# A change to a kernel

A Trainium2 kernel in raw Bass. Each change is traced through the code before it is run; then its result is given, and at the end why.

## The inputs

From the reference program:

~~~python
D_MODEL = 1024
BATCH = 1
SEQ = 256
DEPTH = 1
GLA_HEADS = 4
GLA_DK = D_MODEL // 8
GLA_DV = D_MODEL // 4
GLA_LOWRANK = 16
GLA_GATE_NORM = 16.0
GLA_CHUNK = 64
MOBA_HEADS = 8
MOBA_HD = D_MODEL // 8
MOBA_BLOCK = 256
MOBA_TOPK = 3
MOBA_Q_CHUNK = 16
ROPE_THETA = 500000.0
ROPE_DIM = MOBA_HD // 4
PEER_HEADS = 8
PEER_NKEYS = 128
PEER_N_EXPERTS = PEER_NKEYS * PEER_NKEYS
PEER_DKEY = 256
PEER_TOPK = 16
PEER_TOKEN_CHUNK = 128
DEEPNORM_ALPHA = (2.0 * DEPTH) ** 0.25
DEEPNORM_BETA = (8.0 * DEPTH) ** -0.25
LN_EPS = 1e-5
RMS_EPS = 1e-6
NEG_INF = -1e30
GLA_QK_W = GLA_HEADS * GLA_DK
GLA_V_W = GLA_HEADS * GLA_DV
MOBA_W = MOBA_HEADS * MOBA_HD
IN_SPLITS = (GLA_QK_W, GLA_QK_W, GLA_V_W, GLA_V_W, GLA_LOWRANK, MOBA_W, MOBA_W, MOBA_W, D_MODEL, D_MODEL)
IN_IS_VALUE = (False, False, True, False, False, False, False, True, False, False)
IN_WIDTH = sum(IN_SPLITS)
IN_SPLIT_POINTS = tuple(int(v) for v in np.cumsum(IN_SPLITS)[:-1])
def setup_inputs(seed: int = 0) -> dict:
    key = jax.random.key(seed)
    ks = jax.random.split(key, 16)
    f32 = jnp.float32
    def nrm(k, shape, s):
        return jax.random.normal(k, shape, f32) * s
    col_scale = jnp.concatenate([jnp.full((w,), DEEPNORM_BETA if is_v else 1.0, f32)
                                 for w, is_v in zip(IN_SPLITS, IN_IS_VALUE)])
    return {
        "x": nrm(ks[0], (BATCH, SEQ, D_MODEL), 1.0),
        "w_in": nrm(ks[1], (DEPTH, D_MODEL, IN_WIDTH), D_MODEL ** -0.5) * col_scale,
        "gla_w_decay": nrm(ks[2], (DEPTH, GLA_LOWRANK, GLA_QK_W), GLA_LOWRANK ** -0.5),
        "gla_b_decay": nrm(ks[3], (DEPTH, GLA_QK_W), 0.1),
        "gla_norm_g": 1.0 + nrm(ks[4], (DEPTH, GLA_DV), 0.02),
        "w_out": nrm(ks[5], (DEPTH, D_MODEL, D_MODEL), D_MODEL ** -0.5 * DEEPNORM_BETA),
        "ln1_g": 1.0 + nrm(ks[6], (DEPTH, D_MODEL), 0.02),
        "ln1_b": nrm(ks[7], (DEPTH, D_MODEL), 0.02),
        "peer_w_q": nrm(ks[8], (DEPTH, D_MODEL, PEER_HEADS * PEER_DKEY), D_MODEL ** -0.5),
        "peer_sub_keys": nrm(ks[9], (DEPTH, 2, PEER_NKEYS, PEER_DKEY // 2), (PEER_DKEY // 2) ** -0.5),
        "peer_u": nrm(ks[10], (DEPTH, PEER_N_EXPERTS, D_MODEL), D_MODEL ** -0.5),
        "peer_v": nrm(ks[11], (DEPTH, PEER_N_EXPERTS, D_MODEL), DEEPNORM_BETA),
        "ln2_g": 1.0 + nrm(ks[12], (DEPTH, D_MODEL), 0.02),
        "ln2_b": nrm(ks[13], (DEPTH, D_MODEL), 0.02),
    }
def setup_inputs(seed=0):
    import zlib
    import numpy as np
    out = dict(_drawn_inputs(seed))
    spreads = {}
    factors = {'gla_norm_g': 3.701, 'ln2_g': 2.89, 'ln2_b': 2.747}
    for name, (base, spread) in spreads.items():
        noise = np.random.default_rng([zlib.crc32(name.encode()), seed]).standard_normal(out[name].shape)
        drawn = base * np.exp(spread * noise) if base else spread * noise
        out[name] = __import__('jax').numpy.asarray(drawn.astype(out[name].dtype))
    for name, factor in factors.items():
        out[name] = (out[name] * factor).astype(out[name].dtype)
    return out
~~~

## The kernel

This version passes the check below. Parts that the changes do not touch are left out, as marked.

~~~python
import numpy as np
import concourse.bass as bass
from concourse import mybir
from concourse.alu_op_type import AluOpType as ALU
F32 = mybir.dt.float32
F32R = mybir.dt.float32r
BF16 = mybir.dt.bfloat16
U32 = mybir.dt.uint32
ACT = mybir.ActivationFunctionType
AX = mybir.AxisListType
P = 128
SEQ, D = 256, 1024
NT = SEQ // P
KC = D // P
W = 1024
NS = 4
AHEAD = NS - 1
# ... lines 18 to 23 left out
PH, NK, TOPK = 8, 128, 16
# ... lines 25 to 27 left out
CW = 512
# ... lines 29 to 39 left out
TILES_IN = NCHUNK * 4
TILES_OUT = D // P
TILES_Q = PH * 2
TILES_U = NK
TILES_V = NK
T_OUT = TILES_IN
T_Q = T_OUT + TILES_OUT
T_U = T_Q + TILES_Q
T_V = T_U + TILES_U
# ... lines 49 to 60 left out
BLK = 8
HOTS = 2
GB = 4
# ... lines 64 to 66 left out
class Tile:
    def __init__(self, first, i=None, per=0):
        self.first, self.i, self.per = first, i, per
        self.slot = first % NS
    def plus(self, n):
        return Tile(self.first + n, self.i, self.per)
    def number(self, add=0):
        return self.first + add if self.i is None else self.i * self.per + (self.first + add)
    def round(self, times=1, add=0):
        r = self.first // NS * times + add
        return r if self.i is None else self.i * (self.per // NS * times) + r
class Chain:
    def __init__(self, eng, sem, spare):
        self.eng, self.sem, self.spare = eng, sem, spare
# ... lines 81 to 90 left out
    def wait(self):
        if self.i is None:
            self.eng.wait_ge(self.sem, self.n)
        else:
            hold(self.eng, self.sem, self.i * self.per + self.n, self.spare)
# ... lines 96 to 101 left out
def hold(eng, sem, value, spare):
    eng.wait_ge(sem, value)
    eng.sem_inc(spare, 1)
def layer(nc, x, xT, w_lr, w_tiles_in, w_tiles_out, w_tiles_q, w_tiles_u, w_tiles_v, w_decay,
# ... lines 106 to 108 left out
    def place(name, shape, dt=F32, alias=None):
        size = int(np.prod(shape[1:])) * (2 if dt is BF16 else 4)
        offset = at[0] if alias is None else alias
        t = nc.alloc_sbuf_tensor_at(name, shape, dt, offset=offset)
        if alias is None:
            at[0] += (size + 31) // 32 * 32
        return t
    ring_at = at[0]
    raw = place("raw", [P, NS, W])
    wlo = place("wlo", [P, NS, W], F32R, alias=ring_at)
    whi = place("whi", [P, NS, W], F32R)
    act_at = at[0]
    ahi = place("ahi", [P, KC, SEQ], F32R)
    alo = place("alo", [P, KC, SEQ], F32R)
    hot_size = BLK * P * 4
    hot_i = [place(f"hot_i{b}", [P, BLK, P], alias=act_at + b * hot_size) for b in range(2)]
    hot_j = [place(f"hot_j{b}", [P, BLK, P], alias=act_at + (2 + b) * hot_size) for b in range(2)]
    xt = place("xt", [P, NT, D])
    ident = place("ident", [P, P])
    keys = place("keys", [P, 2, NK])
# ... lines 129 to 166 left out
    assert at[0] <= nc.sbuf_usable_end, at[0]
    at[0] = work_at
    H = place("H", [P, NK, SEQ])
    SC = NK - 2 * PH
    tail_at = at[0]
    sel = place("sel", [P, 3, NT * P])
# ... lines 173 to 178 stand in the diff
    hot_at = at[0]
    qs = place("qs", [P, 2, SEQ])
    s_cur = place("s_cur", [P, 2, NK])
    s_cut = place("s_cut", [P, 2, NK])
    top = place("top", [P, 2, TOPK])
    topi = place("topi", [P, 2, TOPK], U32)
# ... lines 185 to 192 left out
    raw_ij = [place(f"raw_ij{b}", [P, 2, P, BLK], BF16, alias=hot_at + b * hot_size) for b in range(HOTS)]
# ... lines 194 to 196 left out
    hhi = place("hhi", [P, NS, SEQ], F32R)
    hlo = place("hlo", [P, NS, SEQ], F32R)
# ... lines 199 to 201 left out
    ps = nc.alloc_psum_tensor("ps", [P, 8, CW], F32)
    HID = (2, 3, 4, 5)
    Y_BANKS = (4, 5, 2, 3)
    DS_BANKS = ((4, 5), (6, 7), (4, 5))
    OUTB = (6, 7, 0, 1)
    names = ("raw_full0 raw_full1 raw_full2 raw_full3 in_xT0 in_xT1 in_xT2 in_xT3 in_lr in_x in_small in_ln1 in_ln2 hi_ready "
             "lo_ready_dve lo_ready_pool tiles_used evac_act evac_dve consts act_split_hi "
             "act_split_lo lr_done lr_copied z_done z_read roped mo_tp mo_qk mo_s mo_max mo_exp "
# ... lines 210 to 216 stand in the diff
        pass
    raw_full = [S[f"raw_full{n}"] for n in range(NS)]
    in_xT = [S[f"in_xT{n}"] for n in range(NS)]
    block = nc.Block()
    block.__enter__()
    def spare_hold(e, sem, value):
        hold(e, sem, value, S["spare"])
    @block.sync
    def _(sp):
        def load(tile, src, wait=True):
            if wait:
                sp.wait_ge(S["tiles_used"], tile.number(1 - NS))
            sp.dma_start(raw[:, tile.slot, :], src).then_inc(raw_full[tile.slot], 16)
        for k in range(NS):
# ... lines 231 to 237 left out
        for first, n, src, skip in ((0, TILES_IN, w_tiles_in, 1), (T_OUT, TILES_OUT, w_tiles_out, 0),
                                    (T_Q, TILES_Q, w_tiles_q, 0), (T_U, TILES_U, w_tiles_u, 0),
                                    (T_V, TILES_V, w_tiles_v, 0)):
            with sp.Fori(skip, n // NS) as i:
                for k in range(NS):
                    load(Tile(first + k, i, NS), src[bass.ds(i * NS + k, 1), :, :].rearrange("a p n -> p (a n)"))
        for t, ready in enumerate(("out_ready0", "out_ready")):
            for half in range(2):
                cols = slice(half * CW, (half + 1) * CW)
# ... lines 247 to 250 left out
    def _(pool):
        own = Chain(pool, S["pool_own"], S["spare"])
        def split_lo(tile):
            pool.wait_ge(S["hi_ready"], tile.number(1))
            pool.tensor_tensor(wlo[:, tile.slot, DVE_COLS:], raw[:, tile.slot, DVE_COLS:],
                               whi[:, tile.slot, DVE_COLS:].bitcast(F32), ALU.subtract)\
                .then_inc(S["lo_ready_pool"], 1)
        for m in range(AHEAD):
            split_lo(Tile(m))
# ... lines 260 to 276 left out
        pool.sem_inc(S["consts"], 1)
        for m in range(4):
            split_lo(Tile(m + AHEAD))
# ... lines 280 to 282 left out
        with pool.Fori(1, LOOPED - 2) as i:
            for k in range(4):
                split_lo(Tile(k, i, 4).plus(AHEAD))
        def rope():
            pool.wait_ge(S["in_small"], 96)
            for t in range(NT):
# ... lines 289 to 293 left out
                for n, (a, b) in enumerate(((x1, c), (x2, sn), (x1, sn), (x2, c))):
                    own.step(pool.tensor_tensor(rope_t[:, n, :, :], a, b, ALU.mult))
# ... lines 296 to 298 left out
                own.step(pool.tensor_tensor(x1, rope_t[:, 0, :, :], rope_t[:, 1, :, :], ALU.subtract))
# ... lines 300 to 302 left out
        for m in range(4 * (LOOPED - 2), 4 * LOOPED):
            split_lo(Tile(m + AHEAD))
            next(stretches, None)
        pool.sem_inc(S["roped"], 1)
        def ln_bias(b, done):
            for half in range(2):
                cols = slice(half * CW, (half + 1) * CW)
                pool.tensor_tensor(xt[:, 0, cols], xt[:, 0, cols], b[:, cols], ALU.add).then_inc(S[done], 1)
        for m in range(4 * LOOPED, T_Q - AHEAD):
            split_lo(Tile(m + AHEAD))
            for t in range(NT):
                if m == TIMES_NORM[t]:
                    pool.wait_ge(S["gates_f"], 1)
                    r = proj[:, t, AT["r_a"]:AT["r_a"] + D].rearrange("p (h v) -> p h v", v=GDV)
                    pool.tensor_tensor(r, r, gnorm[:, None, :].to_broadcast([P, GH, GDV]), ALU.mult)\
                        .then_inc(S["gates_p"], 1)
                if m == TIMES_GATE_B[t]:
# ... lines 320 to 322 left out
                    pool.tensor_tensor(yb, yb, proj[:, t, AT["gate_b"]:AT["gate_b"] + D], ALU.mult)\
                        .then_inc(S["gates_p"], 1)
        for k in range(AHEAD):
            tile = Tile(T_Q + k)
            pool.wait_ge(S["hi_ready"], tile.number(1))
            pool.tensor_tensor(wlo[:, tile.slot, :], raw[:, tile.slot, :], whi[:, tile.slot, :].bitcast(F32),
                               ALU.subtract).then_inc(S["lo_ready_pool"], 1)
            if k == 0:
                pool.wait_ge(S["in_ln1"], 32)
                pool.wait_ge(S["ln_times_g"], 1)
                ln_bias(b1b, "ln_done0")
        for m in range(T_Q, T_Q + 4):
# ... lines 335 to 343 stand in the diff
                if n >= HOTS:
                    pool.wait_ge(S["g_done"], n + 1 - HOTS)
                g = gateT[:, n * BLK:n * BLK + POOL_TOKS]
            else:
                pool.wait_ge(S["hot_ready"], i * GB + (b + 1))
                spare_hold(pool, S["g_done"], i * GB + (b + 1 - HOTS))
                g = gateT[:, bass.ds(i * (GB * BLK) + b * BLK, POOL_TOKS)]
            pool.tensor_tensor(hot_j[b % HOTS][:, 0:POOL_TOKS, :],
# ... lines 352 to 365 stand in the diff
            for k in range(NS):
                split_lo(Tile(T_V + k, i, NS).plus(AHEAD))
        split_lo(Tile(T_END - 1))
        pool.wait_ge(S["in_ln2"], 32)
        pool.wait_ge(S["ln_scaled"], 2)
        own.do(pool.tensor_tensor(xt[:, 0, :], xt[:, 0, :], g2b[:, :], ALU.mult))
        ln_bias(b2b, "out_ready0")
    @block.scalar
    def _(act):
        own = Chain(act, S["act_own"], S["spare"])
        def split_hi(tile):
            act.wait_ge(raw_full[tile.slot], tile.round(16, 16))
            act.activation(whi[:, tile.slot, :], raw[:, tile.slot, :], ACT.Copy)\
                .then_inc(S["hi_ready"], 1)
        def evac(c, bank, dst, reg):
            if reg:
                spare_hold(act, S["tiles_used"], c)
            else:
                act.wait_ge(S["tiles_used"], c)
            act.activation(dst, ps[:, bank, :], ACT.Copy).then_inc(S["evac_act"], 1)
        for k in range(NS):
            act.wait_ge(in_xT[k], 16)
            act.activation(ahi[:, 2 * k:2 * k + 2, :], xraw[:, 2 * k:2 * k + 2, :], ACT.Copy)\
                .then_inc(S["act_split_hi"], 1)
            if k < AHEAD:
                split_hi(Tile(k))
        for k in range(8):
            split_hi(Tile(k + AHEAD))
            if k % 4 == 3:
                evac(k + 1, 2 * (k // 4), proj[:, 0, k // 4 * CW:(k // 4 + 1) * CW], False)
            if k == 4:
                act.wait_ge(S["lr_done"], 1)
                act.activation(lrT[:, :], ps[0:GLR, 4, 0:SEQ], ACT.Copy).then_inc(S["lr_copied"], 1)
        with act.Fori(1, LOOPED // 2) as i:
            for k in range(8):
                tile = Tile(k, i, 8)
                split_hi(tile.plus(AHEAD))
                if k % 4 == 3:
                    evac(tile.number(1), 2 * (k // 4), proj[:, 0, bass.ds((i * 2 + k // 4) * CW, CW)], True)
        act.wait_ge(S["z_read"], 1)
        z, l = gla[0][:, :, :, :], gla[1][:, :, :, :]
        own.do(act.activation(l, z, ACT.Abs))
        own.do(act.activation(l, l, ACT.Exp, scale=-1.0))
        act.activation(l, l, ACT.Ln, bias=1.0).then_inc(S["gl_l"], 1)
# ... lines 410 to 415 stand in the diff
                act.activation(proj[:, t, AT["gate_a"] + CW:AT["gate_a"] + D], ps[:, 2 + t, :], ACT.Sigmoid)\
                    .then_inc(S["gate_a_ready"], 1)
        for m in range(4 * LOOPED, T_OUT):
            c, q = divmod(m, 4)
            h = head_at("exp", m)
            if h is not None:
# ... lines 422 to 427 left out
            if h is not None:
                act.wait_ge(S["mo_tp"], h + 1)
                act.activation(qk[:, h % 2, :], ps[:, 4, :], ACT.Copy).then_inc(S["mo_qk"], 1)
            if m == SILU:
# ... lines 432 to 435 left out
                act.sem_inc(S["gates_f"], 1)
            if m == GLA_COPIES:
                act.wait_ge(S["gl_mm"], 1)
                for t in range(NT):
                    act.activation(ksT[:, t, :, :].rearrange("p h d -> p (h d)"), ps[:, 4 + t, :], ACT.Copy)\
                        .then_inc(S["gl_ks"], 1)
            if m == GATE_B:
# ... lines 443 to 446 left out
                act.sem_inc(S["gates_f"], 1)
            for t in range(NT):
                if m == GLA_SSQ[t]:
# ... lines 450 to 453 left out
                    act.sem_inc(S["gl_ssq"], 1)
                if m == GLA_SQRT[t]:
                    act.wait_ge(S["gl_var"], t + 1)
                    act.activation(rrms[:, t * GH:(t + 1) * GH], ssq[:, t * GH:(t + 1) * GH], ACT.Sqrt)\
                        .then_inc(S["gl_sqrt"], 1)
            if m == GATE_A:
                act.wait_ge(S["tiles_used"], T_OUT - 4)
                act.activation(proj[:, :, AT["gate_a"]:AT["gate_a"] + CW], ps[:, 0:2, :], ACT.Sigmoid)\
# ... lines 462 to 467 stand in the diff
            if q == 3 and c == LOOPED + 1:
                act.wait_ge(S["gl_sum"], 1)
                own.do(act.activation(gla[1][:, :, :, :], gla[0][:, :, :, :], ACT.Exp,
                                      scale=-1.0 / GATE_NORM))
                own.step(act.activation(gla[0][:, :, :, :], gla[0][:, :, :, :], ACT.Exp,
                                        scale=1.0 / GATE_NORM))
# ... lines 474 to 477 left out
                               scale=1.0 / GATE_NORM).then_inc(S["gl_exp"], 1)
        def ln_sqrt(n, t):
            act.wait_ge(S["ln_var"], NT * n + t + 1)
            act.activation(rstd[:, t:t + 1], rstd[:, t:t + 1], ACT.Sqrt).then_inc(S["ln_sqrt"], 1)
        def layer_norm(n, t):
            ln_sqrt(n, t)
# ... lines 484 to 495 stand in the diff
                y_high(2)
                y_high(3)
                own.do(act.activation(gate_warm[:, :], ident[:, 0:1], ACT.Sqrt))
            if k == TILES_OUT - AHEAD:
                layer_norm(0, 0)
            if k == TILES_OUT - 1:
                ln_sqrt(0, 1)
        for t in range(NT):
            for j in range(2):
                act.wait_ge(S["x1_tp"], 2 * t + j + 1)
                act.activation(ahi[:, 4 * j:4 * j + 4, t * P:(t + 1) * P],
                               ps[:, 2 + 2 * t + j, :].rearrange("p (k n) -> p k n", n=P), ACT.Copy)\
                    .then_inc(S["act_split_hi"], 1)
        with act.Fori(0, TILES_Q // 4) as i:
            for k in range(4):
                tile = Tile(T_Q + k, i, 4)
                split_hi(tile.plus(AHEAD))
                act.wait_ge(S["tiles_used"], tile.number(1))
                act.activation(qs[:, k % 2, :], ps[:, HID[k], 0:SEQ], ACT.Copy).then_inc(S["q_copied"], 1)
        with act.Fori(0, NT * PH - 1) as i:
            for k in range(8):
                tile = Tile(T_U + k, i, 8)
                if k > 0:
                    split_hi(tile.plus(AHEAD))
                spare_hold(act, S["tiles_used"], tile.number(1))
                act.activation(H[:, bass.ds(i * 8 + k, 1), :].rearrange("p a n -> p (a n)"),
                               ps[:, HID[k % 4], 0:SEQ], ACT.Gelu).then_inc(S["hid_used"], 1)
# ... lines 523 to 534 stand in the diff
                if n >= HOTS:
                    act.wait_ge(S["g_done"], n + 1 - HOTS)
                g = gateT[:, n * BLK + POOL_TOKS:(n + 1) * BLK]
            else:
                act.wait_ge(S["hot_ready"], i * GB + (b + 1))
                spare_hold(act, S["g_done"], i * GB + (b + 1 - HOTS))
                g = gateT[:, bass.ds(i * (GB * BLK) + (b * BLK + POOL_TOKS), BLK - POOL_TOKS)]
            act.activation(gate8[:, b % HOTS, 0:BLK - POOL_TOKS], g, ACT.Copy).then_inc(S["act_own"], 1)
            act.activation(hot_i[b % HOTS][:, :, :], raw_ij[b % HOTS][:, 0, :, :].rearrange("p i n -> p n i"), ACT.Copy)
            act.wait_ge(S["act_own"], own.n + n + 1 if i is None else i * GB + (own.n + b + 1))
            for k in range(POOL_TOKS, BLK):
                last = act.activation(hot_j[b % HOTS][:, k, :], raw_ij[b % HOTS][:, 1, :, k], ACT.Copy,
                                      scale=gate8[:, b % HOTS, k - POOL_TOKS:k - POOL_TOKS + 1])
            last.then_inc(S["hots_wide"], 1)
        act.wait_ge(S["selT_done"], 1)
# ... lines 550 to 558 stand in the diff
                if tile.first - T_V >= NS:
                    act.wait_ge(S["tiles_used"], tile.number(1 - NS))
            else:
                spare_hold(act, S["tiles_used"], tile.number(1 - NS))
# ... lines 563 to 569 stand in the diff
        for k in range(4):
            split_h(Tile(T_V + k + AHEAD))
            split_hi(Tile(T_V + k + AHEAD))
        with act.Fori(1, TILES_V // 4 - 1) as i:
            for k in range(4):
                tile = Tile(T_V + k, i, 4).plus(AHEAD)
                split_h(tile)
                split_hi(tile)
        for m in range(T_END - 4 + AHEAD, T_END):
            split_h(Tile(m))
            split_hi(Tile(m))
        own.n += SEQ // BLK
# ... lines 582 to 585 left out
    def _(dve):
        own = Chain(dve, S["dve_own"], S["spare"])
        def split_lo(tile):
            dve.wait_ge(S["hi_ready"], tile.number(1))
            dve.tensor_tensor(wlo[:, tile.slot, 0:DVE_COLS], raw[:, tile.slot, 0:DVE_COLS],
                              whi[:, tile.slot, 0:DVE_COLS].bitcast(F32), ALU.subtract)\
                .then_inc(S["lo_ready_dve"], 1)
        for k in range(NS):
            dve.wait_ge(S["act_split_hi"], k + 1)
            dve.tensor_tensor(alo[:, 2 * k:2 * k + 2, :], xraw[:, 2 * k:2 * k + 2, :],
                              ahi[:, 2 * k:2 * k + 2, :].bitcast(F32), ALU.subtract)\
                .then_inc(S["act_split_lo"], 1)
            if k < AHEAD:
                split_lo(Tile(k))
        for k in range(8):
            split_lo(Tile(k + AHEAD))
            if k % 4 == 3:
                dve.wait_ge(S["tiles_used"], k + 1)
                dve.tensor_copy(proj[:, 1, k // 4 * CW:(k // 4 + 1) * CW], ps[:, 2 * (k // 4) + 1, :])\
# ... lines 605 to 612 left out
        dve.sem_inc(S["z_read"], 1)
        with dve.Fori(1, LOOPED // 2) as i:
            for k in range(8):
                tile = Tile(k, i, 8)
                split_lo(tile.plus(AHEAD))
                if k % 4 == 3:
                    spare_hold(dve, S["tiles_used"], tile.number(1))
                    dve.tensor_copy(proj[:, 1, bass.ds((i * 2 + k // 4) * CW, CW)],
                                    ps[:, 2 * (k // 4) + 1, :]).then_inc(S["evac_dve"], 1)
        def decay_sums():
            dve.wait_ge(S["gl_l"], 1)
            own.do(dve.scalar_tensor_tensor(out=gla[1][:, :, :, :].rearrange("p h c t -> p (h c t)"),
                                            in0=gla[0][:, :, :, :].rearrange("p h c t -> p (h c t)"), scalar=0.0,
                                            in1=gla[1][:, :, :, :].rearrange("p h c t -> p (h c t)"),
                                            op0=ALU.min, op1=ALU.subtract))
            yield
            dve.wait_ge(S["consts"], 1)
            for h in range(GH):
                own.step(dve.tensor_tensor_scan(gla[2][:, h, :, :].rearrange("p c t -> p (c t)"), scan_mask[:, :],
                                                gla[1][:, h, :, :].rearrange("p c t -> p (c t)"), 0.0,
                                                ALU.mult, ALU.add))
# ... lines 634 to 638 left out
            own.step(dve.tensor_tensor(rows(gla[0][:, :, :, :]), b_all,
                                       b_all[:, :, GC // 2 - 1:GC // 2].to_broadcast([P, GH * NCH, GC]),
                                       ALU.subtract))
            own.do(dve.tensor_tensor(rows(gla[4][:, :, :, :]),
                                     b_all[:, :, GC - 1:GC].to_broadcast([P, GH * NCH, GC]), b_all,
                                     ALU.subtract))
            dve.sem_inc(S["gl_sum"], 1)
        scale = HD ** -0.5
        def normalize(h):
            dve.wait_ge(S["mo_exp"], 2 * h + 2)
            own.step(dve.reciprocal(rrow[:, h % 2, :], rowsum[:, h % 4, :]))
            dve.wait_ge(S["mo_o"], h + 1)
            own.wait()
            for t in range(NT):
                last = dve.tensor_scalar(proj[:, t, h * HD:(h + 1) * HD], ps[:, 7, t * P:(t + 1) * P],
                                         rrow[:, h % 2, t:t + 1], None, ALU.mult)
            last.then_inc(S["mo_out"], 1)
# ... lines 656 to 661 stand in the diff
            own.do(dve.tensor_tensor(z, z, proj[:, t, AT["gate_a"] + half * CW:AT["gate_a"] + (half + 1) * CW],
                                     ALU.mult))
            dve.tensor_tensor(yb, yb, z, ALU.add).then_inc(S["y_ready"], 1)
        for m in range(4 * LOOPED, T_OUT):
            c, q = divmod(m, 4)
            h = head_at("normalize", m)
            if h is not None:
                normalize(h)
            h = head_at("maxima", m)
            if h is not None:
# ... lines 672 to 675 left out
                dve.tensor_scalar(nmax[:, h % 2, :], nmax[:, h % 2, :], -scale, None, ALU.mult)\
                    .then_inc(S["mo_max"], 1)
            h = head_at("probs_copy", m)
            if h is not None:
                dve.wait_ge(S["mo_pt"], h + 1)
                dve.tensor_copy(probsT[:, h % 2, :], ps[:, 6, 0:3 * P]).then_inc(S["mo_ptc"], 1)
            for b in range(2):
                if m == GLA_QK[b]:
# ... lines 684 to 687 left out
                    for n in (0, 3):
                        dve.scalar_tensor_tensor(out=part(n), in0=ps[:, 4 + b, :], scalar=GDK ** -0.5,
                                                 in1=part(n), op0=ALU.mult, op1=ALU.mult)
                    for n in (1, 4):
                        last = dve.tensor_tensor(part(n), ps[:, 6 + b, :], part(n), ALU.mult)
# ... lines 693 to 700 left out
            if m == GLA_STATE[0]:
                dve.wait_ge(S["gl_ds"], 1)
                own.do(dve.tensor_copy(state[:, 0, :, :].rearrange("p (b h) v -> p b (h v)", b=2), ps[:, 4:6, :]))
                dve.sem_inc(S["gl_state"], 1)
            for n in range(1, NCH - 1):
                if m == GLA_STATE[n]:
                    dve.wait_ge(S["gl_ds"], n + 1)
                    for h in range(GH):
                        bank = DS_BANKS[n][h // 2]
                        own.step(dve.scalar_tensor_tensor(out=state[:, n, h, :], in0=state[:, n - 1, h, :],
                                                          scalar=elast[:, h, n:n + 1],
                                                          in1=ps[:, bank, (h % 2) * GDV:(h % 2 + 1) * GDV],
                                                          op0=ALU.mult, op1=ALU.add))
                    own.wait()
                    dve.sem_inc(S["gl_state"], 1)
            for t in range(NT):
                four = slice(t * GH, (t + 1) * GH)
                if m == GLA_VAR[t]:
                    dve.wait_ge(S["gl_ssq"], t + 1)
                    dve.tensor_scalar(ssq[:, four], ssq[:, four], 1.0 / GDV, RMS_EPS, ALU.mult, ALU.add)\
                        .then_inc(S["gl_var"], 1)
                if m == GLA_RMS[t]:
# ... lines 723 to 725 left out
                    for h in range(GH):
                        f = proj[:, t, AT["r_a"] + h * GDV:AT["r_a"] + (h + 1) * GDV]
                        own.step(dve.scalar_tensor_tensor(out=f, in0=gla_banks(t, h),
                                                          scalar=rrms[:, t * GH + h:t * GH + h + 1], in1=f,
                                                          op0=ALU.mult, op1=ALU.mult))
                    own.wait()
            if m == Y_HALF:
                dve.wait_ge(S["gates_p"], 2 * NT)
# ... lines 734 to 739 stand in the diff
            if q == 3 and c < NCHUNK - 2:
# ... lines 741 to 752 stand in the diff
        y_low(1)
        for k in range(TILES_OUT - AHEAD):
            split_lo(Tile(T_OUT + k + AHEAD))
            if k == Y_LATE - 1:
                y_low(2)
                y_low(3)
        def layer_norm(banks, n, g, b, tiles, done):
            def total(t):
                for half in range(2):
                    xs = xt[:, t, half * CW:(half + 1) * CW]
                    own.step(dve.scalar_tensor_tensor(out=xs, in0=xs, scalar=ALPHA, in1=ps[:, banks[2 * t + half], :],
                                                      op0=ALU.mult, op1=ALU.add))
                own.wait()
                for half in range(2):
                    own.step(dve.bn_stats(stats[:, t, half, :], xt[:, t, half * CW:(half + 1) * CW]))
# ... lines 768 to 771 left out
            def apply(t):
                dve.wait_ge(S["ln_sqrt"], NT * n + t + 1)
                own.do(dve.reciprocal(rstd[:, t:t + 1], rstd[:, t:t + 1]))
                halves = [slice(half * CW, (half + 1) * CW) for half in range(2)]
                for cols in halves:
                    own.step(dve.scalar_tensor_tensor(out=xt[:, t, cols], in0=xt[:, t, cols], scalar=mv[:, t, 0:1],
                                                      in1=g[:, cols], op0=ALU.subtract, op1=ALU.mult))
                own.wait()
                for cols in halves:
                    dve.scalar_tensor_tensor(out=xt[:, t, cols], in0=xt[:, t, cols], scalar=rstd[:, t:t + 1],
                                             in1=b[:, cols], op0=ALU.mult, op1=ALU.add).then_inc(S[done], 1)
            dve.wait_ge(S["half_done"], n + 1)
# ... lines 784 to 786 left out
            dve.scalar_tensor_tensor(out=shift[:, :], in0=mv[:, 0, 0:1], scalar=-1.0, in1=rstd[:, 0:1],
                                     op0=ALU.mult, op1=ALU.mult).then_inc(S["ln_shift"], 1)
            if n == 0:
                dve.wait_ge(S["ln_scaled"], 1)
                dve.tensor_tensor(xt[:, 0, :], xt[:, 0, :], g, ALU.mult).then_inc(S["ln_times_g"], 1)
            dve.wait_ge(S["tiles_used"], tiles)
            if n == 0:
                dve.sem_inc(S["lo_ready_dve"], AHEAD)
# ... lines 795 to 798 left out
        def x1_low(t):
            for j in range(2):
                dve.wait_ge(S["act_split_hi"], NS + 4 + 2 * t + j + 1)
                part = (slice(None), slice(4 * j, 4 * j + 4), slice(t * P, (t + 1) * P))
                dve.tensor_tensor(alo[part], ps[:, 2 + 2 * t + j, :].rearrange("p (k n) -> p k n", n=P),
                                  ahi[part].bitcast(F32), ALU.subtract).then_inc(S["act_split_lo"], 1)
        dve.wait_ge(S["in_x"], 16)
        dve.wait_ge(S["in_ln1"], 32)
        layer_norm(OUTB, 0, g1b[:, :], b1b[:, :], T_Q, "ln_done")
        x1_low(1)
        with dve.Fori(0, TILES_Q // 4) as i:
            for k in range(4):
                tile = Tile(T_Q + k, i, 4)
                split_lo(tile.plus(AHEAD))
                spare_hold(dve, S["sc_done"], i * 4 + (k + 1))
                dst = H[:, SC:NK, :].rearrange("p (t h) n -> p t (h n)", t=NT)
                dve.tensor_copy(dst[:, :, bass.ds(i * (4 * NK) + k * NK, NK)],
                                ps[:, k % 2, 0:2 * NK].rearrange("p (t k) -> p t k", t=NT))\
                    .then_inc(S["sc_copied"], 1)
        def routing(i):
            dve_max, dve_idx = dve.max, dve.max_index
            own.do(dve.tensor_copy(s_cur[:, :, :].rearrange("p a k -> p (a k)"),
                                   H[:, bass.ds(i + SC, 1), :].rearrange("p a n -> p (a n)")))
# ... lines 822 to 838 left out
            own.step(dve.tensor_copy(sel[:, 2, bass.ds(i * TOPK, TOPK)], best[:, :]))
# ... lines 840 to 848 left out
            for a in range(2):
                own.step(dve.tensor_tensor(hot16[:, a, :, :], hot16[:, a, :, :],
                                           topf[:, a, None, :].to_broadcast([P, TOPK, TOPK]), ALU.mult))
            own.wait()
            yield
            for a in range(2):
                own.step(dve.tensor_reduce(sel[:, a, bass.ds(i * TOPK, TOPK)], hot16[:, a, :, :], AX.X, ALU.add))
            own.wait()
            yield
        spare_hold(dve, S["sc_copied"], TILES_Q)
        with dve.Fori(0, NT * PH - 1) as i:
            own.enter(i, 28)
            steps = routing(i)
            for k in range(8):
                split_lo(Tile(T_U + k, i, 8).plus(AHEAD))
# ... lines 864 to 872 left out
        def hots(n, b, i=None):
            if i is not None:
                spare_hold(dve, S["hots_wide"], i * GB + (b + 1 - HOTS))
                spare_hold(dve, S["j_scaled"], i * GB + (b + 1 - HOTS))
            elif n >= HOTS:
                dve.wait_ge(S["hots_wide"], n + 1 - HOTS)
                dve.wait_ge(S["j_scaled"], n + 1 - HOTS)
            toks = slice(n * BLK, (n + 1) * BLK) if i is None else bass.ds(i * (GB * BLK) + b * BLK, BLK)
            dve.tensor_tensor(raw_ij[b % HOTS][:, :, :, :], iota8[:, None, :, :].to_broadcast([P, 2, P, BLK]),
                              selT[:, :, toks][:, :, None, :].to_broadcast([P, 2, P, BLK]), ALU.is_equal)\
# ... lines 883 to 894 stand in the diff
            split_lo(Tile(T_V - 8 + k).plus(AHEAD))
            if k < 4:
                next(steps, None)
                next(steps, None)
            if k == 3:
                for _ in steps:
                    pass
                own.do(dve.tensor_tensor(by_head(gdiff[:, :]), vals,
                                         vals[:, :, 0:1].to_broadcast([P, NT * PH, TOPK]), ALU.subtract))
                dve.sem_inc(S["r_neg"], 1)
            if k == 4:
# ... lines 906 to 908 left out
                own.do(dve.tensor_tensor(vals, by_head(gdiff[:, :]),
                                         gsum[:, :, None].to_broadcast([P, NT * PH, TOPK]), ALU.mult))
                dve.sem_inc(S["sel_done"], 1)
        dve.wait_ge(S["sel_tp"], 1)
        own.step(dve.tensor_copy(selT[:, :, :].rearrange("p a n -> p (a n)"), ps[:, 6, :]))
        own.do(dve.tensor_copy(gateT[:, :], ps[:, 7, 0:SEQ]))
        dve.sem_inc(S["selT_done"], 1)
        dve.wait_ge(S["iota8_ready"], 1)
        hots(0, 0)
        hots(1, 1)
        split_lo(Tile(T_V))
        hots(2, 2)
        split_lo(Tile(T_V + 1))
        split_lo(Tile(T_V + 2))
        def first_lo(t):
            for k in range(AHEAD):
                dve.wait_ge(S[("first_hi", "w_hi")[t]], k + 1)
                slot, tok = (T_V + k) % NS, slice(t * P, (t + 1) * P)
                dve.tensor_tensor(hlo[:, slot, tok], H[:, k, tok], hhi[:, slot, tok].bitcast(F32), ALU.subtract)\
                    .then_inc(S[("first_lo", "w_lo")[t]], 1)
        dve.wait_ge(S["hid_used"], TILES_U)
        into_h(0, 0)
        with dve.Fori(0, SEQ // BLK // GB - 1) as i:
            for b in range(GB):
                hots(b + LAG, b + LAG, i)
                into_h(b + 1, b + 1, i)
        hots(SEQ // BLK - 1, GB - 1)
        into_h(SEQ // BLK - 3, 1)
        into_h(SEQ // BLK - 2, 2)
        dve.wait_ge(S["j_scaled"], SEQ // BLK)
        dve.wait_ge(S["hots_wide"], SEQ // BLK)
        first_lo(0)
        into_h(SEQ // BLK - 1, 3)
        first_lo(1)
        def split_h(tile):
            n = tile.number(-T_V)
            if tile.i is None:
                dve.wait_ge(S["w_hi"], n + 1)
                src = H[:, n, :]
            else:
                dve.wait_ge(S["w_hi"], tile.number(1 - T_V))
                src = H[:, bass.ds(n, 1), :].rearrange("p a n -> p (a n)")
            dve.tensor_tensor(hlo[:, tile.slot, :], src, hhi[:, tile.slot, :].bitcast(F32), ALU.subtract)\
                .then_inc(S["w_lo"], 1)
        for k in range(4):
            split_h(Tile(T_V + k + AHEAD))
            split_lo(Tile(T_V + k + AHEAD))
        with dve.Fori(1, TILES_V // 4 - 1) as i:
            for k in range(4):
                tile = Tile(T_V + k, i, 4).plus(AHEAD)
                split_h(tile)
                split_lo(tile)
        for m in range(T_END - 4 + AHEAD, T_END):
            split_h(Tile(m))
            split_lo(Tile(m))
# ... lines 964 to 966 left out
    def _(pe):
# ... lines 968 to 983 left out
        for q in range(4):
            pe.wait_ge(S["act_split_lo"], q + 1)
# ... lines 986 to 1109 left out
        def turn_y(half):
            pe.wait_ge(S["y_ready"], NT * (half + 1))
            for b in (2 * half, 2 * half + 1):
# ... lines 1113 to 1117 left out
                last.then_inc(S["y_tp"], 1)
# ... lines 1119 to 1125 left out
        for k in range(TILES_OUT - TAIL):
            if k == Y_LATE:
                turn_y(1)
            pe.wait_ge(S["act_split_lo"], NS + k // 2 + 1)
            tile = Tile(T_OUT + k)
# ... lines 1131 to 1133 left out
        pe.wait_ge(S["act_split_lo"], NS + 4)
        for t in range(NT):
            for k in range(TILES_OUT - TAIL, TILES_OUT):
                tile = Tile(T_OUT + k)
# ... lines 1138 to 1141 left out
            if t == 0:
                last.then_inc(S["half_done"], 1)
# ... lines 1144 to 1149 left out
        pe.wait_ge(S["act_split_lo"], NS + 8)
        def by_tokens(tile, bank):
            tile_ready(tile)
            for k in range(KC):
                cols = slice(k * P, (k + 1) * P)
                o = ps[:, bank, 0:SEQ]
                wh, wl = whi[:, tile.slot, cols], wlo[:, tile.slot, cols]
                last = three(o, wh, wl, ahi[:, k, :], alo[:, k, :], k == 0, k == KC - 1)
            last.then_inc(S["tiles_used"], 1)
        def scores(k, i=None):
            if i is None:
# ... lines 1161 to 1170 left out
        by_tokens(Tile(T_Q), HID[0])
        for k in range(4):
            by_tokens(Tile(T_Q + k + 1), HID[(k + 1) % 4])
            scores(k)
        with pe.Fori(1, TILES_Q // 4) as i:
            for k in range(4):
                by_tokens(Tile(T_Q + k + 1, i, 4), HID[(k + 1) % 4])
# ... lines 1178 to 1180 left out
        with pe.Fori(1, TILES_U // 4 - 1) as i:
# ... lines 1182 to 1184 left out
        for m in range(T_V - 4, T_V):
            if m == T_V - 1:
                pe.wait_ge(S["sel_done"], 1)
# ... lines 1188 to 1191 left out
                last.then_inc(S["sel_tp"], 1)
            pe.wait_ge(S["hid_used"], m - T_U - 3)
            by_tokens(Tile(m), HID[m % 4])
        def gate_tables(n, b, i=None):
            if i is None:
                pe.wait_ge(S["hots_wide"], n + 1)
                pe.wait_ge(S["j_scaled"], n + 1)
            else:
# ... lines 1200 to 1205 stand in the diff
            last.then_inc(S["g_done"], 1)
        pe.wait_ge(S["selT_done"], 1)
        pe.wait_ge(S["hid_used"], TILES_U)
        for n in range(GB):
            gate_tables(n, n)
        with pe.Fori(1, SEQ // BLK // GB) as i:
            for b in range(GB):
                gate_tables(None, b, i)
        def values(tile, t, start, stop):
            tok = slice(t * P, (t + 1) * P)
            for half in range(2):
                cols = slice(half * CW, (half + 1) * CW)
                o = ps[:, 2 * t + half, :]
                hh, hl = hhi[:, tile.slot, tok], hlo[:, tile.slot, tok]
                wh, wl = whi[:, tile.slot, cols], wlo[:, tile.slot, cols]
                pe.matmul(o, hh, wh, start=start, stop=False)
                pe.matmul(o, hh, wl, start=False, stop=False)
                last = pe.matmul(o, hl, wh, start=False, stop=stop)
            return last
# ... lines 1225 to 1235 stand in the diff
            values(Tile(T_V + k), 1, k == 0, False).then_inc(S["tiles_used"], 1)
        values_ready(Tile(T_V + AHEAD))
        values(Tile(T_V + AHEAD), 0, False, False)
        values(Tile(T_V + AHEAD), 1, False, False).then_inc(S["tiles_used"], 1)
        with pe.Fori(1, TILES_V // 4 - 1) as i:
            for k in range(4):
                tile = Tile(T_V + k, i, 4)
# ... lines 1243 to 1249 left out
        for t in range(NT):
# ... lines 1251 to 1255 left out
            if t == 0:
                last.then_inc(S["half_done"], 1)
# ... lines 1258 to 1264 left out
def kernel(x, w_in, gla_w_decay, gla_b_decay, gla_norm_g, w_out, ln1_g, ln1_b,
# ... lines 1266 to 1279 left out
    arrays = {
# ... lines 1281 to 1283 left out
        "w_tiles_in": c(w.reshape(4, 2, P, NCHUNK, CW).transpose(3, 0, 2, 1, 4).reshape(TILES_IN, P, W)),
        "w_tiles_out": c(a["w_out"][0].reshape(TILES_OUT, P, W)),
        "w_tiles_q": c(a["peer_w_q"][0].reshape(KC, P, TILES_Q, P).transpose(2, 1, 0, 3).reshape(TILES_Q, P, W)),
        "w_tiles_u": c(a["peer_u"][0].reshape(NK, NK, KC, P).transpose(0, 3, 2, 1).reshape(TILES_U, P, W)),
# ... lines 1288 to 1302 left out
~~~

## The check

Each version is built for the chip and then run in the instruction-level simulator with its race detector on. The run must end, and the outputs must be finite and agree with the reference within bounds. A version can fail by a data race, a semaphore race, a deadlock, NaN or inf, wrong values, a read of memory that it has not written, or a refusal by the build. The simulator fills memory that was never written with NaN and refuses most reads of bytes that still belong to an earlier tile.

## Change 1, to the kernel above

~~~diff
--- before.py
+++ after.py
@@ -173,6 +173,7 @@
     selT = place("selT", [P, 2, SEQ], BF16)
     gateT = place("gateT", [P, SEQ])
     iota8 = place("iota8", [P, P, BLK], BF16)
+    g_copy = place("g_copy", [P, HOTS, NK])
     gate8 = place("gate8", [P, HOTS, BLK])
     gdiff = place("gdiff", [P, NT * P])
     gsum = place("gsum", [P, NT * PH])
@@ -210,7 +211,7 @@
              "mo_pt mo_ptc mo_o mo_out gl_l gl_sum gl_exp gl_tp gl_qk gl_mm gl_ks gl_att gl_ds "
              "gl_state gl_o gl_ssq gl_var gl_sqrt gates_f gates_p gate_a_ready y_ready y_tp out_done ln_var ln_shift ln_scaled ln_times_g "
              "ln_sqrt ln_half ln_pool ln_done x1_tp ln_done0 out_ready0 q_copied sc_done sc_copied hid_used r_neg r_exp "
-             "half_done sel_done sel_tp selT_done iota8_ready hot_ready j_scaled hots_wide g_done g_used first_hi first_lo w_hi w_lo v_done out_ready "
+             "half_done sel_done sel_tp selT_done iota8_ready hot_ready j_scaled hots_wide g_done g_used g_copied g_used_pool first_hi first_lo w_hi w_lo v_done out_ready "
              "stored dve_own pool_own act_own spare ").split()
     S = {n: nc.alloc_semaphore(n) for n in names}
     class s:
@@ -335,9 +336,11 @@
             split_lo(Tile(m + AHEAD))
         pool.wait_ge(S["ln_done"], 2)
         pool.tensor_copy(iota8[:, :, :], iota[:, :, None].to_broadcast([P, P, BLK])).then_inc(S["iota8_ready"], 1)
-        with pool.Fori(1, (T_V - T_Q) // NS) as i:
+        with pool.Fori(1, (T_V - T_Q) // NS - 1) as i:
             for k in range(NS):
                 split_lo(Tile(T_Q + k, i, NS).plus(AHEAD))
+        for m in range(T_V - NS, T_V - 1):
+            split_lo(Tile(m + AHEAD))
         def scale_j(n, b, i=None):
             if i is None:
                 pool.wait_ge(S["hot_ready"], n + 1)
@@ -352,14 +355,30 @@
                                raw_ij[b % HOTS][:, 1, :, 0:POOL_TOKS].rearrange("p j n -> p n j"),
                                g[:, :, None].to_broadcast([P, POOL_TOKS, P]), ALU.mult)\
                 .then_inc(S["j_scaled"], 1)
+        def into_h_pool(n, b, i=None):
+            if i is None:
+                pool.wait_ge(S["g_copied"], n + 1)
+                tok = slice((n + 1) * BLK - 1, (n + 1) * BLK)
+            else:
+                spare_hold(pool, S["g_copied"], i * GB + (n + 1))
+                tok = bass.ds(i * (GB * BLK) + ((n + 1) * BLK - 1), 1)
+            h = H[:, :, tok].rearrange("p i n -> p (n i)")
+            pool.tensor_tensor(h, h, g_copy[:, b % HOTS, :], ALU.mult).then_inc(S["g_used_pool"], 1)
         pool.wait_ge(S["selT_done"], 1)
         pool.wait_ge(S["tiles_used"], T_V)
         for n in range(GB):
             scale_j(n, n)
+            if n >= HOTS:
+                into_h_pool(n - HOTS, n)
+            if n == 1:
+                split_lo(Tile(T_V + AHEAD - 1))
         with pool.Fori(1, SEQ // BLK // GB) as i:
             for b in range(GB):
                 scale_j(None, b, i)
-        pool.wait_ge(S["g_used"], SEQ // 8)
+                into_h_pool(b - HOTS, b, i)
+        for n in range(SEQ // BLK - HOTS, SEQ // BLK):
+            into_h_pool(n, n)
+        pool.wait_ge(S["g_used"], SEQ // BLK)
         pool.dma_start(g2b[:, :], ln2_g.to_broadcast([P, D])).then_inc(S["in_ln2"], 16)
         pool.dma_start(b2b[:, :], ln2_b.to_broadcast([P, D])).then_inc(S["in_ln2"], 16)
         with pool.Fori(0, TILES_V // NS - 1) as i:
@@ -410,6 +429,10 @@
         scale = HD ** -0.5
         def gla_banks(t, h):
             return ps[:, ((6, 7), (4, 5))[t][h // 2], (h % 2) * GDV:(h % 2 + 1) * GDV]
+        def y_high(b):
+            act.wait_ge(S["y_tp"], b + 1)
+            act.activation(ahi[:, 2 * b:2 * b + 2, :].rearrange("p k n -> p (k n)"), ps[:, Y_BANKS[b], :],
+                           ACT.Copy).then_inc(S["act_split_hi"], 1)
         def gate_a_rest():
             act.wait_ge(S["tiles_used"], T_OUT)
             for t in range(NT):
@@ -462,6 +485,8 @@
                     .then_inc(S["gate_a_ready"], 1)
             if m == T_OUT - 1:
                 gate_a_rest()
+                y_high(0)
+                y_high(1)
             split_hi(Tile(m + AHEAD))
             if q == 3 and c < NCHUNK - 2:
                 evac(m + 1, 2 * (c % 2), proj[:, 0, c * CW:(c + 1) * CW], False)
@@ -484,12 +509,6 @@
             act.wait_ge(S["ln_shift"], n + 1)
             act.activation(xt[:, t, :], xt[:, t, :], ACT.Identity, bias=shift[:, :], scale=rstd[:, t:t + 1])\
                 .then_inc(S["ln_scaled"], 1)
-        def y_high(b):
-            act.wait_ge(S["y_tp"], b + 1)
-            act.activation(ahi[:, 2 * b:2 * b + 2, :].rearrange("p k n -> p (k n)"), ps[:, Y_BANKS[b], :],
-                           ACT.Copy).then_inc(S["act_split_hi"], 1)
-        y_high(0)
-        y_high(1)
         for k in range(TILES_OUT):
             split_hi(Tile(T_OUT + k + AHEAD))
             if k == Y_LATE - 1:
@@ -523,12 +542,23 @@
                 if k == 0:
                     split_hi(tile.plus(AHEAD))
         for m in range(T_V - 8, T_V):
-            split_hi(Tile(m + AHEAD))
+            if m < T_V - 1:
+                split_hi(Tile(m + AHEAD))
             act.wait_ge(S["tiles_used"], m + 1)
             act.activation(H[:, m - T_U, :], ps[:, HID[m % 4], 0:SEQ], ACT.Gelu).then_inc(S["hid_used"], 1)
             if m == T_V - 4:
                 act.wait_ge(S["r_neg"], 1)
                 act.activation(gdiff[:, :], gdiff[:, :], ACT.Exp).then_inc(S["r_exp"], 1)
+        def copy_g(n, b, i=None):
+            if i is None:
+                act.wait_ge(S["g_done"], n + 1)
+                if n >= HOTS:
+                    act.wait_ge(S["g_used_pool"], n + 1 - HOTS)
+            else:
+                spare_hold(act, S["g_done"], i * GB + (n + 1))
+                spare_hold(act, S["g_used_pool"], i * GB + (n + 1 - HOTS))
+            act.activation(g_copy[:, b % HOTS, :], ps[:, 2 * (b % GB) + 1, CW - P:], ACT.Copy)\
+                .then_inc(S["g_copied"], 1)
         def scale_hots(n, b, i=None):
             if i is None:
                 act.wait_ge(S["hot_ready"], n + 1)
@@ -550,9 +580,14 @@
         act.wait_ge(S["tiles_used"], T_V)
         for n in range(GB):
             scale_hots(n, n)
+            if n > 0:
+                copy_g(n - 1, n - 1)
+            if n == 1:
+                split_hi(Tile(T_V + AHEAD - 1))
         with act.Fori(1, SEQ // BLK // GB) as i:
             for b in range(GB):
                 scale_hots(None, b, i)
+                copy_g(b - 1, b - 1, i)
         def split_h(tile):
             n = tile.number(-T_V)
             if tile.i is None:
@@ -563,7 +598,10 @@
             src = H[:, n, :] if tile.i is None else H[:, bass.ds(n, 1), :].rearrange("p a n -> p (a n)")
             act.activation(hhi[:, tile.slot, :], src, ACT.Copy).then_inc(S["w_hi"], 1)
         for t, blocks in enumerate((SEQ // BLK // NT, SEQ // BLK)):
+            if t == 1:
+                copy_g(SEQ // BLK - 1, SEQ // BLK - 1)
             act.wait_ge(S["g_used"], blocks)
+            act.wait_ge(S["g_used_pool"], blocks)
             for k in range(AHEAD):
                 act.activation(hhi[:, (T_V + k) % NS, t * P:(t + 1) * P], H[:, k, t * P:(t + 1) * P], ACT.Copy)\
                     .then_inc(S[("first_hi", "w_hi")[t]], 1)
@@ -656,6 +694,11 @@
         sums = decay_sums()
         def gla_banks(t, h):
             return ps[:, ((6, 7), (4, 5))[t][h // 2], (h % 2) * GDV:(h % 2 + 1) * GDV]
+        def y_low(b):
+            dve.wait_ge(S["act_split_hi"], NS + b + 1)
+            dve.tensor_tensor(alo[:, 2 * b:2 * b + 2, :].rearrange("p k n -> p (k n)"), ps[:, Y_BANKS[b], :],
+                              ahi[:, 2 * b:2 * b + 2, :].rearrange("p k n -> p (k n)").bitcast(F32),
+                              ALU.subtract).then_inc(S["act_split_lo"], 1)
         def y(t, half):
             z = proj[:, t, AT["r_a"] + half * CW:AT["r_a"] + (half + 1) * CW]
             yb = proj[:, t, half * CW:(half + 1) * CW]
@@ -734,6 +777,8 @@
                 dve.wait_ge(S["gate_a_ready"], 1)
                 for t in range(NT):
                     y(t, 0)
+            if m == T_OUT - 1:
+                y_low(0)
             split_lo(Tile(m + AHEAD))
             if c == LOOPED + 1 or c == LOOPED and q == 3:
                 next(sums, None)
@@ -741,12 +786,6 @@
                 dve.wait_ge(S["tiles_used"], m + 1)
                 dve.tensor_copy(proj[:, 1, c * CW:(c + 1) * CW], ps[:, 2 * (c % 2) + 1, :])\
                     .then_inc(S["evac_dve"], 1)
-        def y_low(b):
-            dve.wait_ge(S["act_split_hi"], NS + b + 1)
-            dve.tensor_tensor(alo[:, 2 * b:2 * b + 2, :].rearrange("p k n -> p (k n)"), ps[:, Y_BANKS[b], :],
-                              ahi[:, 2 * b:2 * b + 2, :].rearrange("p k n -> p (k n)").bitcast(F32),
-                              ALU.subtract).then_inc(S["act_split_lo"], 1)
-        y_low(0)
         for t in range(NT):
             dve.wait_ge(S["gate_a_ready"], t + 2)
             y(t, 1)
@@ -883,12 +922,12 @@
                 .then_inc(S["hot_ready"], 1)
         def into_h(n, b, i=None):
             if i is None:
-                dve.wait_ge(S["g_done"], n + 1)
+                dve.wait_ge(S["g_copied"], n + 1)
             else:
-                spare_hold(dve, S["g_done"], i * GB + (b + 1))
-            toks = slice(n * BLK, (n + 1) * BLK) if i is None else bass.ds(i * (GB * BLK) + b * BLK, BLK)
+                spare_hold(dve, S["g_copied"], i * GB + (b + 1))
+            toks = slice(n * BLK, (n + 1) * BLK - 1) if i is None else bass.ds(i * (GB * BLK) + b * BLK, BLK - 1)
             hv = H[:, :, toks].rearrange("p i n -> p n i")
-            g = ps[:, 2 * (b % GB):2 * (b % GB) + 2, :].rearrange("p b (n i) -> p (b n) i", i=NK)
+            g = ps[:, 2 * (b % GB):2 * (b % GB) + 2, :].rearrange("p b (n i) -> p (b n) i", i=NK)[:, 0:BLK - 1, :]
             dve.tensor_tensor(hv, hv, g, ALU.mult).then_inc(S["g_used"], 1)
         steps = routing(NT * PH - 1)
         for k in range(5):
@@ -1200,6 +1239,7 @@
                 pe.wait_ge(S["hots_wide"], i * GB + (b + 1))
                 pe.wait_ge(S["j_scaled"], i * GB + (b + 1))
                 pe.wait_ge(S["g_used"], i * GB + (b + 1 - GB))
+                pe.wait_ge(S["g_copied"], i * GB + (b + 1 - GB))
             for k in range(BLK):
                 last = pe.matmul(ps[:, 2 * b + k // 4, (k % 4) * P:(k % 4 + 1) * P], hot_j[b % HOTS][:, k, :],
                                  hot_i[b % HOTS][:, k, :], start=True, stop=True)
@@ -1225,11 +1265,13 @@
         def values_ready(tile):
             pe.wait_ge(S["w_lo"], tile.number(1 - T_V))
             tile_ready(tile)
+        pe.wait_ge(S["g_copied"], SEQ // BLK - 3)
         pe.wait_ge(S["g_used"], SEQ // BLK - 3)
         for k in range(AHEAD):
             pe.wait_ge(S["first_lo"], k + 1)
             tile_ready(Tile(T_V + k))
             values(Tile(T_V + k), 0, k == 0, False)
+        pe.wait_ge(S["g_copied"], SEQ // BLK - 2)
         pe.wait_ge(S["g_used"], SEQ // BLK - 2)
         for k in range(AHEAD):
             values_ready(Tile(T_V + k))
~~~

### Trace

1. The hunks, in order.
- `g_copy` [P, 2, 128] F32, 1024 bytes, is placed between `iota8` and `gate8`.
- New semaphores: `g_copied`, `g_used_pool`.
- Pool: the split loop ends one trip earlier, with three unrolled splits after it.
- Pool: `into_h_pool` multiplies one token per block in `H`; the split of `T_V + 2` moves after `scale_j(1)`; `SEQ // 8` becomes `SEQ // BLK`.
- ACT: `y_high` is defined earlier; calls 0 and 1 move to `m == T_OUT - 1`, before `split_hi`.
- ACT: `split_hi(T_V + 2)` moves after `copy_g(0)`; `copy_g` reads PSUM bank 2b+1, columns 384 to 511; the first-H split also waits on `g_used_pool`.
- DVE: `y_low(0)` moves to `m == T_OUT - 1`; `into_h` takes seven tokens and waits on `g_copied`.
- PE: extra waits on `g_copied` in `gate_tables` and before `values`.

2. Are all weight tiles still split once and in order? T_V - T_Q = 16 + 128 = 144, or 36 groups. The old Pool loop ran i = 1..35, up to m = T_V-1. The new one runs i = 1..34, up to m = T_V-5. The unrolled m = T_V-4, T_V-3, T_V-2 split tiles T_V-1, T_V, T_V+1, and `split_lo(Tile(T_V + AHEAD - 1))` at n == 1 splits T_V+2. ACT skips only m = T_V-1 and does T_V+2 at n == 1. `hi_ready` stays in tile order. DVE still does T_V+2 after `hots(2, 2)`. Counts agree.

3. Can the moved split of T_V+2 deadlock? ACT issues `scale_hots(0)`, `scale_hots(1)`, `copy_g(0)`, `split_hi`. `copy_g(0)` needs `g_done` 1, so PE `gate_tables(0)` needs `hots_wide` 1, `j_scaled` 1 and `hid_used` TILES_U. All three precede the Pool and DVE waits on `hi_ready` T_V+3: Pool has done `scale_j(0)` and `scale_j(1)`, and DVE has done `hots(0)` and `hots(1)`. DVE's `hots(2)` needs only counts of 1. There is no cycle.

4. Does `copy_g` read the right token? PE writes k = 7 at bank 2b+1, (7 % 4) * 128 = 384. `CW - P` = 384, width 128. In the loop, b = 0 gives `copy_g(-1, -1, i)`: bank 2 * (-1 % 4) + 1 = 7, slot -1 % 2 = 1, wait `g_done` ≥ 4i, which is block 4i-1 finished. At i = 1 that is block 3, bank 7, correct. The last trip, i = 7, b = 3, copies block 30; `copy_g(31, 31)` at t == 1 takes bank 7, slot 1. Every block is copied once.

5. Can ACT and DVE read bank 2b+1 together? DVE `into_h` now waits on `g_copied` n+1, which ACT raises on completing that read. PE reuses the banks four blocks later, after `g_used` and `g_copied` of 4i+b+1-4. The Trainium skill's PSUM page makes simultaneous reads by two engines in one bank and quadrant a collision; here the two are ordered. ACT on block n+1 and DVE on block n use different bank pairs.

6. Is `g_copy` overwritten early? `copy_g(n)` waits for `g_used_pool` ≥ n-1, so block n-2, the former user of slot n % 2, is finished. For loop b = 0, i = 1 (block 3) the value is 4 + (-1 + 1 - 2) = 2, blocks 0 and 1 used. For block 31 it is 30. Pool reads slot b % 2 with b equal to n modulo 2. Its wait in the loop is `i * GB + (b - 1)`: for i = 1, b = 0 that is 3, block 2 copied; the token start is 32 + (-1)*8 - 1 = 23, the last token of block 2. Correct.

7. Is the Pool operand legal? `H[:, :, tok]` has n of size 1 and i of stride 256; `"p i n -> p (n i)"` merges a size-1 dim. The load `rearrange("a p n -> p (a n)")` merges a size-1 dim whose stride does not match either. Both Pool inputs are in SBUF, F32, so the no-PSUM rule for GpSimd in the Trainium skill's PSUM page is kept; that rule explains the ACT copy. DVE's g view spans 7 rows of stride 128 over two adjacent banks, the same view as before, shortened, with only one PSUM input.

8. Do DVE and Pool collide in `H`? DVE takes tokens 8n..8n+6, Pool 8n+7; the bytes are disjoint. The GELU writes precede both: `g_copied` follows `g_done`, which follows PE's `hid_used` TILES_U. Readers: ACT's first split waits `g_used` and `g_used_pool` of 16, then 32. DVE's `first_lo` waits on `first_hi` or `w_hi`, so it inherits Pool's completion. No reader escapes.

9. Does the gate loop cycle? At stage n, ACT does `scale_hots(n)` then `copy_g(n-1)`, needing `g_done` n and `g_used_pool` n-2. Pool does `scale_j(n)` then `into_h_pool(n-2)`, needing copy n-2, from ACT stage n-1. DVE's `into_h(m)` needs copy m, at ACT stage m+1, which needs `hots(m+1)`; DVE has already issued `hots(m+2)`. `gate_tables(n-1)` needs use of block n-5. At the end `into_h_pool(30)` and `(31)` need copies 30 and 31; copy 31 needs Pool count 30, reached in Pool's loop. DVE's `first_lo(0)` needs `first_hi`, gated at 16. All close.

10. PE values: t = 0 writes banks 0 and 1, last held by block 28, and waits for 29 on both counters; t = 1 writes banks 2 and 3, block 29, and waits for 30. Closed.

11. Does a later buffer alias `g_copy`? Lines 194 to 196, which may reset `at[0]`, are left out. Suppose `hhi` began at `tail_at`: sel 3072 + selT 1024 fill `hhi`, and gateT 1024 + iota8 2048 + `g_copy` 1024 fill `hlo`, so `g_copy` would be `hlo` slot 3. T_V is a multiple of 4, so slot 3 is first written for T_V+3, after `w_hi` 4, which ACT raises after `g_used_pool` 32. That layout is safe too. The space total cannot be formed from the printed lines; growth is 1 KiB.

12. The y move. ACT at T_OUT-1 runs `gate_a_rest()`, whose wait on `tiles_used` T_OUT frees `ahi`; then `y_high(0)` waits on `y_tp` 1. `y_low(0)` waits for `act_split_hi` NS+1, after that same wait, so `alo` is free as well. Is there a cycle through `split_hi(T_OUT + 2)`, now behind `y_tp`? PE's tile T_OUT-1 was split at m = T_OUT-4, and `y_ready` 2 comes from DVE at `Y_HALF`, before `y_low(0)` in any iteration. `y(t, 0)` needs `gates_p` 4 from Pool, which would stall behind `split_lo(T_OUT + 2)` only if `TIMES_NORM` or `TIMES_GATE_B` were T_OUT-1 or later. Those constants and the `turn_y(0)` call are left out, so this remains an unsettled risk. DVE's `y(t, 1)` needs `gate_a_ready` 2 and 3, raised before `y_high`.

13. Weighing: no printed line gives a fault. The residual risks are the unseen constants of step 12 and the extra 1 KiB. The riskiest new access is Pool's read-modify-write of every eighth token in `H`, beside DVE; disjoint tokens and `act.wait_ge(S["g_used_pool"], blocks)` close it. The forecast is a pass.

Verdict before the run: it passes the check (chance of passing: 82 in 100).

### Result

The version passed the check.

## Why change 1 passed

A near version failed with a data race:

~~~text
PsumBankConflict: PSUM bank conflict (core 0): DVE READ(ps) and the earlier Activation READ(ps) both use PSUM bank 1, partitions 0-31, and nothing orders them: the earlier instruction is Activation instruction #453 and engine DVE is only synchronized with Activation instructions through #452.
Prior Instruction I-1347 : ACT Activation wait:S[g_done]>=1 out=[dt.float32@g_copy_106_set:[[256, 128], [1, 128]]] in=[dt.float32@ps_set+896:[[4096, 128], [1, 128]], 0, 1, 0] func=ActivationFunctionType.Copy  update:S[g_copied]++1
[cut]
~~~

From that version to this one (the hunks that bear on the fault; 5 others are left out):

~~~diff
--- before.py
+++ after.py
@@ -922,7 +923,7 @@
         def into_h(n, b, i=None):
             if i is None:
-                dve.wait_ge(S["g_done"], n + 1)
+                dve.wait_ge(S["g_copied"], n + 1)
             else:
-                spare_hold(dve, S["g_done"], i * GB + (b + 1))
+                spare_hold(dve, S["g_copied"], i * GB + (b + 1))
             toks = slice(n * BLK, (n + 1) * BLK - 1) if i is None else bass.ds(i * (GB * BLK) + b * BLK, BLK - 1)
             hv = H[:, :, toks].rearrange("p i n -> p n i")
~~~

The change lets ACT and DVE read the same gate-table PSUM banks. `copy_g` reads `ps[:, 2 * (b % GB) + 1, CW - P:]` on ACT, while `into_h` reads banks `2 * (b % GB)` and `2 * (b % GB) + 1` on DVE. Disjoint columns do not help. The Trainium skill's PSUM page states that two different engines on one bank and quadrant collide, reads against reads included, and the message applies the same rule.

The line that keeps it right is `dve.wait_ge(S["g_copied"], n + 1)`, with its loop form `spare_hold(dve, S["g_copied"], i * GB + (b + 1))`. DVE starts on a block only after ACT's read of that block has completed. PE's added `g_copied` waits guard the rewrite of the bank.

The near version had both engines wait on `g_done`: DVE in `into_h`, ACT before its copy. The copy named in the message waits for `S[g_done]>=1` and reads `ps_set+896`, which is 512 + 384: bank 1, the last token of block 0. The conflicting DVE read of `ps`, synchronized with Activation only through #452, is likely `into_h(0, 0)`. In the passing kernel before the change ACT did not read these tables, so `g_done` sufficed for DVE.

On a chip. No chip run of this version is shown, and a pass in the simulator leaves that open.

The trace in hindsight. The forecast was right. Step 5 decided it: "DVE `into_h` now waits on `g_copied` n+1" is the very line that the near version lacks. The recount agrees: bank 7 and slot 1 for `copy_g(-1, -1, i)`, a wait of 3 and token 23 for Pool at i = 1, b = 0, and Pool count 30 before copy 31.

Step 11 rested on a supposed layout, step 12 on constants and a call left out. Step 9's `hots(m+2)` uses `LAG`, whose definition is not printed, though the loop ends imply 3. The pass settles the doubts of steps 11 and 12 for the checker. Step 13 ranked the write to `H` as the riskiest access; the near version broke at step 5's bank instead.

To carry over. When part of a PSUM read moves to a second engine, check that one engine's read waits on the other's completion for each shared bank and quadrant, even where both only read disjoint columns; a shared wait on the producer does not order them.
